# A change to a kernel

A Trainium2 kernel in raw Bass. Each change is traced through the code before it is run; then its result is given, and at the end why.

## The inputs

From the reference program:

~~~python
D_MODEL = 1024
BATCH = 1
SEQ = 256
DEPTH = 2
DEC_BATCH = 1
DEC_SEQ = 512
PAST_LEN = 128
PLE_DIM = 256
HG_WIDTH = D_MODEL // 2
HG_HEADS = 4
HG_DK = HG_WIDTH // HG_HEADS
HG_DV = HG_WIDTH // HG_HEADS
HG_CHUNK = 64
LB_FLOOR = 1e-30
DA_WIDTH = D_MODEL // 2
DA_HEADS = 4
DA_DV = DA_WIDTH // DA_HEADS
DA_DH = DA_DV // 2
Q_BLOCK = 128
D_FF = 2816
CONV_W = 3
ROPE_THETA = 10000.0
EPS = 1e-6
IN_COLS = 5 * HG_WIDTH + 3 * DA_WIDTH + 2 * D_MODEL
kernel_name = "hybrid_hgrn2_diffattn_encoder"
_drawn_inputs = setup_inputs
def setup_inputs(seed: int = 0) -> dict:
    key = jax.random.key(seed)
    ks = jax.random.split(key, 24)
    def nrm(k, shape, s):
        return s * jax.random.normal(k, shape, jnp.float32)
    def gain(k, shape):
        return 1.0 + 0.05 * jax.random.normal(k, shape, jnp.float32)
    return {
        "x_prompt": nrm(ks[0], (BATCH, SEQ, D_MODEL), 1.0),
        "x_sample": nrm(ks[1], (DEC_BATCH, DEC_SEQ, D_MODEL), 1.0),
        "p_prompt": nrm(ks[2], (DEPTH, BATCH, SEQ, PLE_DIM), 1.0),
        "p_sample": nrm(ks[3], (DEPTH, DEC_BATCH, DEC_SEQ, PLE_DIM), 1.0),
        "w_in": nrm(ks[4], (DEPTH, D_MODEL, IN_COLS), D_MODEL ** -0.5),
        "hgrn_lb_logits": nrm(ks[5], (DEPTH, 2, HG_WIDTH), 0.1),
        "hgrn_gnorm": gain(ks[6], (DEPTH, HG_DV)),
        "diff_lambda": nrm(ks[7], (DEPTH, 4, DA_DH), 0.1),
        "diff_subln": gain(ks[8], (DEPTH, DA_DV)),
        "w_branch_a": nrm(ks[9], (DEPTH, HG_WIDTH, D_MODEL), HG_WIDTH ** -0.5),
        "w_branch_b": nrm(ks[10], (DEPTH, DA_WIDTH, D_MODEL), DA_WIDTH ** -0.5),
        "w_out": nrm(ks[11], (DEPTH, D_MODEL, D_MODEL), D_MODEL ** -0.5),
        "norm_mix_pre": gain(ks[12], (DEPTH, D_MODEL)),
        "norm_mix_post": gain(ks[13], (DEPTH, D_MODEL)),
        "w_up": nrm(ks[14], (DEPTH, D_MODEL, 2 * D_FF), D_MODEL ** -0.5),
        "conv_w": nrm(ks[15], (DEPTH, CONV_W, 2 * D_FF), CONV_W ** -0.5),
        "conv_b": nrm(ks[16], (DEPTH, 2 * D_FF), 0.01),
        "w_down": nrm(ks[17], (DEPTH, D_FF, D_MODEL), D_FF ** -0.5),
        "norm_ffn_pre": gain(ks[18], (DEPTH, D_MODEL)),
        "norm_ffn_post": gain(ks[19], (DEPTH, D_MODEL)),
        "w_ple": nrm(ks[20], (DEPTH, PLE_DIM, D_MODEL), PLE_DIM ** -0.5),
        "w_ple_gate": nrm(ks[21], (DEPTH, D_MODEL, D_MODEL), D_MODEL ** -0.5),
        "norm_ple": gain(ks[22], (DEPTH, D_MODEL)),
    }
def setup_inputs(seed=0):
    import zlib
    import numpy as np
    out = dict(_drawn_inputs(seed))
    spreads = {}
    factors = {'hgrn_lb_logits': 21.666, 'conv_b': 5.339}
    for name, (base, spread) in spreads.items():
        noise = np.random.default_rng([zlib.crc32(name.encode()), seed]).standard_normal(out[name].shape)
        drawn = base * np.exp(spread * noise) if base else spread * noise
        out[name] = jnp.asarray(drawn.astype(out[name].dtype))
    for name, factor in factors.items():
        out[name] = (out[name] * factor).astype(out[name].dtype)
    return out
~~~

## The kernel

This version passes the check below. Parts that the changes do not touch are left out, as marked.

~~~python
import math
from contextlib import ExitStack
import concourse.bass as bass
from concourse import mybir
ALU = mybir.AluOpType
ACT = mybir.ActivationFunctionType
F32 = mybir.dt.float32
F32R = mybir.dt.float32r
U8 = mybir.dt.uint8
AX_X = mybir.AxisListType.X
P = 128
DEPTH = 2
TP, TS = 256, 512
T = TP + TS
NT = T // P
D = 1024
KD = D // P
HW = 512
NH = 4
DA_DH = 64
PLE = 256
FF = 2816
NFF = FF // P
EPS = 1e-6
LB_FLOOR = 1e-30
HALVES = ((0, TP), (TP, TS))
LEVELS = (1, 2, 4, 8, 16, 32, 64)
NL = len(LEVELS)
FW, BW = 0, 1
NEAR = ((2, 3), (3, 2), (4, 5), (5, 4), (0, 1), (1, 0))
FAR = ((FW, (2, 3), (4, 5)), (BW, (4, 5), (2, 3)))
N_AX = len(NEAR) + 6
SEQ_OF = [(0, TP)] * (TP // P) + [(TP, TS)] * (TS // P)
ISLOTS = 2048
HP, QR = P // 2, P // 4
GROUPS = ((0, 1), (2, 4), (5, 6), (3, 7))
TOKEN_U = 3
ZROWS = 6
IN_UNITS = [(0, TOKEN_U), (1, TOKEN_U)] + [(h, u) for h in range(NH) for u in range(3)] + [(2, TOKEN_U), (3, TOKEN_U)]\
    + [(None, u) for u in range(2 * NH)]
N_IN = len(IN_UNITS)
I0, I1 = 2, 14
DENSE = 15
# ... lines 44 to 50 stand in the diff
U_UP = 32
U_DN = 54
N_DN = 42
U_PE = U_DN + N_DN
U_PG = U_PE + 2
N_UNITS = U_PG + 4
HF = NFF // 2
HT = 3
TH = HT * P
TO = 512 - TH
N0 = 3
PRODUCTS = ("P1", "P5", "P6", "P2", "P7", "P3", "P4")
PLACE = {"B11": 0, "B21": 1, "T1": 2, "T2": 3, "T3": 4, "N4": 5, "B22": 6}
RAW_AT = {"B11": 0, "B21": 512, "T1": 1024, "T2": 1536, "T3": 0, "N4": 512, "B12": 1024, "B22": 1536}
TURNED = [(k, t) for k in ("S1", "S2", "S4", "S3") for t in range(HT)]
PSUM_SPLIT = tuple((t, 0) for t in range(HT, NT))
TURN_BANK = ((6, 7), (6, 7), (6, 7), (6, 7), (1, 3), (5, 7))
def spilled(j):
    return j < N0 or HF <= j < NFF - 1
CREDIT = 2
def lambda_init(l):
    return 0.8 - 0.6 * math.exp(-0.3 * l)
class Steps:
    def __init__(self, sem, names, credit=0):
        self.sem, self.names, self.n, self.credit = sem, list(names), len(names), credit
        self.index = {s: i for i, s in enumerate(self.names)}
        assert len(self.index) == self.n
        self.next = 0
    def step(self, name):
        assert self.names[self.next] == name, (self.names[self.next], name)
        self.next = (self.next + 1) % self.n
        return self.sem, 1
    def at(self, it, name):
        return it * self.n + (self.index[name] + 1 + self.credit)
    def before(self, it, name):
        return it * self.n + (self.index[name] + 1 + self.credit - self.n)
    def last(self, it):
        return self.at(it, self.names[-1])
def view(ap, offset, dims):
    return bass.AP(tensor=ap.tensor, offset=ap.offset + offset, ap=[list(ap.ap[0])] + [list(d) for d in dims])
def norm_names(engine, residual):
    out = []
    for s in range(NT + 2):
        r, n, h = s, s - 1, s - 2
        split = {"act": ([f"raw{h}_0"] if h < HT else []) + [f"hi{h}_0", f"raw{h}_1", f"hi{h}_1"],
                 "dve": [f"lo{h}_0", f"lo{h}_1"], "pool": [], "pe": []}[engine] if h >= 0 else []
# ... lines 97 to 112 left out
            out += {"act": [f"sqx{n}"], "dve": [f"hn{n}"], "pool": [f"mx{n}", f"rs{n}"], "pe": [f"tr{n}_0", f"tr{n}_1"]}[engine]
        if h >= 0:
            out += {"act": first_raws(h - 1) + [f"hi{h}_0", f"hi{h}_1"], "dve": [f"lo{h}_0", f"lo{h}_1"], "pool": [], "pe": []}[engine]
    return out + (first_raws(NT - 1) if engine == "act" else [])
def first_raws(t):
    return [f"raw{t}_{k}" for k in range(2) if t < HT or k] if t >= 0 else []
def first_bank(L, t, k):
    return (3, 5)[k] if (t % 2 if L == 0 else t in (2, 4)) else 6 + k
def tail_names(engine):
    out = []
    for s in range(NT + 3):
        r, n, h = s, s - 1, s - 3
        if r < NT:
            out += {"act": [f"sqd{i}" for i in range(HT, NT)] if r == HT else [], "dve": [f"ra{r}", f"rb{r}", f"rx{r}"],
                    "pool": [f"sy{r}", f"ry{r}"], "pe": []}[engine]
        if h >= 0:
            out += {"act": [f"hi{h}_0", f"hi{h}_1"], "dve": [f"lo{h}_0", f"lo{h}_1"], "pool": [], "pe": []}[engine]
        if 0 <= n < NT:
            out += {"act": [f"sqx{n}"], "dve": [f"hn{n}"], "pool": [f"mx{n}", f"rs{n}"], "pe": []}[engine]
        if h >= 0 and engine == "pe":
            out += [f"tr{h}_0", f"tr{h}_1"]
    return out
def product(n):
    q, i = divmod(n, 6)
    return q, 2 * i, 2 if i < 5 else 1
SUM_W = (2, 3, 4, 6)
FIRST_BANK = (0, 3, 0, 3, 0, 3, 0)
OPENS, ADDS = (0, 1, 3), (2, 4, 5, 6)
A_OF = ((0, 0), (1, 0), (0, 0), (0, 1), (0, 1), (1, 0), (1, 1))
A_SUM = {2: "S2", 4: "S3", 5: "S4"}
W_OF = ((0, 0), (1, 0), (1, 1), None, (0, 0), (1, 1), (1, 0))
STREAMED = [n for n in range(N_DN) if W_OF[n // 6]]
PIECES = len(STREAMED) + 2
def side_parts(h, s):
    first, slots = SIDE_STARTS[h], SLOTS[h]
    return [(DENSE + n // 8, n % 8) for n in range(first + sum(slots[:s]), first + sum(slots[:s + 1]))]
def side_halves(h, s):
    if s == PRE:
        return [(j, p // 4) for j, p in side_parts(h - 1, len(SLOTS[h]) - 1) if p % 4 == 3] if h else []
    return [(j, p // 4) for j, p in side_parts(h, s - 1) if p % 4 == 3]
def side_splits(h, s):
    return [j + 1 for j, p in side_parts(h, s) if p == 1]
COPIED = (*range(BLOCK_LEVEL), NL - 1)
def gla_names():
    act = ["km0", "dg"] + [f"km{l}" for l in range(1, NL)] + ["x7s", "x7p", "x8t", "x8s"]
    pe = ["diag"] + [f"lv{l}" for l in range(NL)] + ["lv7s", "lv7p", "lv8t", "lv8s", "o"]
    dve = []
    for l in range(NL):
        dve += [f"uk{l}", f"uq{l}"] + ([f"cp{l}"] if l in COPIED else [])
    dve += ["uk7", "uq7"]
    out = ["o", "ss", "on", "ab0", "ab1"]
    return act, dve, pe, out
def att_names():
    act, dve, pe = ["nb0", "e0_0", "e0_1"], ["mx0", "rc0", "lr0", "al0"], ["sc0"]
    for k in range(NT + 1):
        if k + 1 < NT:
            pe += [f"sc{k + 1}"]
            dve += [f"{x}{k + 1}" for x in ("mx", "rc", "lr", "al")]
        pe += [f"tra{k}", f"av{k}"] if k < NT else []
        act += ([f"oc{k - 1}"] if k else []) + ([f"nb{k + 1}", f"e{k + 1}_0", f"e{k + 1}_1"] if k + 1 < NT else []) + ([f"at{k}"] if k < NT else [])
    pe += ["tro0", "tro1"]
    act += ["sq", "ab0", "ab1"]
    dve += ["ss", "on"]
    return act, dve, pe
def build(nc, x_in, p_in, w_in, lb_logits, gnorm, lam_in, subln, w_a, w_b, w_out, n_mix_pre, n_mix_post,
          w_up, conv_p, w_down, n_ffn_pre, n_ffn_post, w_ple, w_ple_gate, n_ple, ident_in, masks_in,
          rope_in, out):
    with ExitStack() as ctx:
        place = [(nc.sbuf_base + 31) // 32 * 32]
        def put(name, shape, dt, offset=None):
            size = mybir.dt.size(dt)
            for s in shape[1:]:
                size *= s
            if offset is None:
                offset = place[0]
                place[0] += (size + 31) // 32 * 32
            return nc.alloc_sbuf_tensor_at(name, shape, dt, offset=offset), offset, offset + (size + 31) // 32 * 32
        def keep(name, shape, dt=F32):
            return put(name, shape, dt)[0]
        ident = keep("ident", [P, P])
        masks = keep("masks", [P, NL, P], U8)
        lbl = keep("lbl", [P, NH * 2 * DEPTH])
        lbtab = keep("lbtab", [P, DEPTH * NH * 6])
        laytab = keep("laytab", [P, DEPTH * 2])
        lay_now = keep("lay_now", [P, 2])
        lams = keep("lams", [P, 16])
        conv_all = keep("conv_all", [P, NFF, 8])
        gn_col = keep("gn_col", [P, 1])
        sl_col = keep("sl_col", [P, 1])
        ssx = keep("ssx", [P, NT])
        rsx = keep("rsx", [P, NT])
        ssy = keep("ssy", [P, 2 * NT])
        rsy = keep("rsy", [P, NT])
        msx = keep("msx", [P, NT])
        msy = keep("msy", [P, NT])
        half_neg = keep("half_neg", [P, NT])
        exp_ahead = keep("exp_ahead", [P, 1])
        st_g = keep("st_g", [P, 4, NT])
        st_t = keep("st_t", [P, 4, NT])
        mx = keep("mx", [P, 2, 2])
# ... lines 213 to 253 left out
        SQ1 = AT
        O1, ab1 = AX[:, 0:NT, :], view(AX[:], 0, [[1, T]])
# ... lines 256 to 293 left out
        GB, AB = (0, 1, 2), (3, 4, 5)
        JK = put("JK", [P, 512], F32, m_end - 2048)[0]
        ps = ctx.enter_context(nc.psum_tensor("ps", [P, 8, 512], F32))
        zT = nc.dram_tensor("zT", [(ZROWS * NH + 4 * NH) * P, T], F32, kind="Internal").ap()
        abD = nc.dram_tensor("abD", [2 * NH * P, T], F32, kind="Internal").ap()
        pD = nc.dram_tensor("pD", [NFF * P, T], F32, kind="Internal").ap()
        zN = nc.dram_tensor("zN", [T, NH * 2 * P], F32, kind="Internal").ap()
        def sem(name):
            return ctx.enter_context(nc.semaphore(name))
        const_ld = sem("constants_loaded")
        id_ld = sem("identity_loaded")
        s_pre = sem("first_row_loaded")
        const_ok = sem("constants_ready")
        lam_exp = sem("lambda_exponentials")
        waited = sem("waited")
        w_loaded = [sem("unit_loaded_slot0"), sem("unit_loaded_slot1")]
        w_hi = sem("unit_high_part")
        w_lo = sem("unit_low_part")
        warm_ok = sem("warm_operand_written")
        half_hi = sem("first_unit_first_half_high")
        half_lo = sem("first_unit_first_half_low")
        w_used = sem("unit_used")
        dn_ld = [sem(f"down_piece_loaded_{i}") for i in range(4)]
        bw_ld = [sem(f"down_quarters_loaded_{i}") for i in range(3)]
        s_x = [sem(f"x_tiles_loaded_{n}") for n in range(3)]
        s_x0 = [sem(f"first_x_loaded_{t}") for t in range(NT)]
        s_xm = sem("x_loaded_for_ple")
        s_wr = sem("rows_loaded")
        s_lay = sem("layer_constants_loaded")
        s_out = sem("x_stored")
        s_p = sem("p_loaded")
        z_st = [sem(f"projection_stored_{b}") for b in range(2)]
        z_mid = sem("projection_first_half")
        z_out = sem("projection_out_of_psum")
        z_tok = sem("token_first_bank_out_of_psum")
        z_quarter = sem("projection_first_quarter_stored")
        z_last = sem("last_projection_past_first_rows")
        ab_st = [sem("gla_head_stored"), sem("att_head_stored")]
        s_ab = sem("heads_loaded")
        s_fz, s_v, s_g, s_qk, s_vd = (sem(n) for n in ("gla_qf_loaded", "gla_v_loaded", "gla_g_loaded", "att_qk_loaded", "att_v_loaded"))
        p_st = [sem(f"product_stored_{u}") for u in range(2)]
        s_rl = [sem(f"products_loaded_{i}") for i in range(4)]
        s_gt = [sem("gates_loaded_0"), sem("gates_loaded_1")]
        def steps(name, names, credit=False):
            return Steps(sem(name), names, len(names) if credit else 0)
        lay_dve = steps("layer_dve", ["lay", "slw"])
        n1 = {e: steps(f"norm1_{e}", first_names(e)) for e in ("act", "dve", "pool", "pe")}
        nr = {e: steps(f"resnorm_{e}", norm_names(e, True)) for e in ("act", "dve", "pool", "pe")}
        ga, gd, gp, go = gla_names()
        G_gate = steps("gla_gates", ["silu_q", "silu_g", "sig", "sig_neg"])
        G_f = steps("gla_forget", ["f0", "f1"])
        G_key = steps("gla_keys", ["k0", "k1", "ks", "qp"])
        G_tot = steps("gla_totals", [f"tot{l + 1}" for l in range(NL)])
        G_act, G_dve, G_pe = steps("gla_act", ga), steps("gla_dve", gd), steps("gla_pe", gp)
        G_sq = steps("gla_squares", ["sq"])
        G_out = steps("gla_output", go)
        G_tro = steps("gla_turned", ["tro0", "tro1"])
        G_pool = steps("gla_pool", ["ms", "rs"])
        A_rope = steps("att_rope", ["cqk", "sqk", "radd"])
        ta, td, tp = att_names()
        A_act, A_dve, A_pe = steps("att_act", ta), steps("att_dve", td), steps("att_pe", tp)
        A_pool = steps("att_pool", ["ms", "rs"])
        A_table = steps("exponential_table", ["in"])
        ab_act = steps("ab_act", [f"h{c}" for c in range(KD)])
        ab_dve = steps("ab_dve", [f"l{c}" for c in range(KD)])
        br_pe = steps("br_pe", ["blk0", "blk1"])
        br_act = steps("br_act", [f"{k}{u}_{b}" for u in range(2) for b in range(2) for k in ("sg", "mh")])
        br_dve = steps("br_dve", [f"{k}{u}_{b}" for u in range(2) for b in range(2) for k in ("ta", "tb", "m", "ml")], True)
        wo_pe = steps("wo_pe", [f"a{c}_{t}" for c in range(2) for t in range(NT - 1)])
        wo_act = steps("wo_act", [f"sq{t}" for t in range(NT)])
        wo_dve = steps("wo_dve", [f"y{t}" for t in range(NT)])
        up_pe = steps("up_pe", [f"blk{j}" for j in range(N0)])
        up_act = steps("up_act", [f"{k}{j}" for j in range(NFF) for k in ("cg", "cv", "ge")])
        up_dve = steps("up_dve", [f"{k}{j}" for j in range(NFF) for k in
                                  ("g0l", "g1l", "g0r", "g1r", "v0l", "v1l", "v0r", "v1r", "pr")])
        row_dve = steps("turned_sums", [f"{k}_{t}" for t in range(HT) for k in ("S1", "S2", "S3")] + [f"S4_{t}" for t in range(HT)])
        row_act = steps("sums_high", [f"{k}_{t}" for k, t in TURNED])
        row_lo = steps("sums_low", [f"{k}_{t}" for k, t in TURNED])
        w_sum = steps("weight_sums", [f"{k}{j}" for j in range(N0, NFF) for k in ("T1", "T2", "T3", "N4")])
        in_row = steps("norm_turned_sums", [f"{k}_{t}" for t in range(HT) for k in ("S1", "S2", "S3")] + [f"S4_{t}" for t in range(HT)])
        in_row_hi = steps("norm_sums_high", [f"{k}_{t}" for k, t in TURNED])
        in_row_lo = steps("norm_sums_low", [f"{k}_{t}" for k, t in TURNED])
        in_w_sum = steps("in_weight_sums", [f"{k}{e}" for e in range(I0, I1) for k in ("T1", "T2", "T3", "N4")])
        in_parts = {e: ["B11B21", "T1", "B22", "T2"] if e == I0 else ["B22", "T1T2", "B11B21"] for e in range(I0, I1)}
        in_hi = steps("in_quarters_high", [f"{k}{e}" for e in range(I0, I1) for k in in_parts[e]])
        in_lo = steps("in_quarters_low", [f"{k}{e}" for e in range(I0, I1) for k in in_parts[e]])
        in_pe = steps("in_products", [f"{k}{e}" for e in range(I0, I1) for k in PRODUCTS[:-1]])
        in_act = steps("in_copies", [f"{k}_{e}" for e in range(I0, I1) for k in ("p1", "p5", "u2", "u3", "c21")])
        in_dve = steps("in_sums", [f"{k}_{e}" for e in range(I0, I1) for k in ("c11", "c22", "c12")])
        q_parts = {j: ["B11B21", "T1", "T2", "B22"] if j == N0 else ["B22", "T1T2", "B11B21"] for j in range(N0, NFF)}
        q_hi = steps("quarters_high", [f"{k}{j}" for j in range(N0, NFF) for k in q_parts[j]])
        q_lo = steps("quarters_low", [f"{k}{j}" for j in range(N0, NFF) for k in q_parts[j]])
        q_pe = steps("quarter_products", [f"{k}{j}" for j in range(N0, NFF) for k in PRODUCTS[:-1]])
        q_act = steps("quarter_copies", [f"{k}_{j}" for j in range(N0, NFF) for k in ("p1", "p5", "u2", "u3", "c21")])
        q_dve = steps("quarter_sums", [f"{k}_{j}" for j in range(N0, NFF) for k in ("c11", "c22", "c12")])
        s1_dve = steps("first_a_sums", [f"s{j}" for j in range(HF, NFF)])
        dn_pe = steps("dn_pe", [f"q{q}_{t}" for q in range(7) for t in range(HT - 1)])
        def copies_act(n):
            out = []
            for q, name, first in ((0, "s1", 5), (2, "s2", 17), (3, "s5", 23), (None, "sqc", 28)):
                if first <= n < first + HT:
                    out.append((q, name, n - first))
            if 32 <= n < 32 + HT:
                out.append((None, "sqc", HT + n - 32))
# ... lines 398 to 545 left out
        def _(sp):
# ... lines 547 to 579 left out
            for L in range(DEPTH):
                for j, (h, u) in enumerate(IN_UNITS):
# ... lines 582 to 585 left out
                    for head in range(1, NH):
                        first = SIDE_STARTS[head - 1] + sum(SLOTS[head - 1][:5])
# ... lines 588 to 621 left out
        def _(pe):
# ... lines 623 to 728 left out
            def gla_diagonal(it):
                pe.wait_ge(G_key.sem, G_key.at(it, "ks"))
                if it:
                    pe.wait_ge(G_out.sem, G_out.at(it - 1, "o"))
                for c in range(NT):
                    for r in range(4):
                        at, t0 = GB[1] * 512 + 256 + c * P + r * QR, c * P + r * QR
                        ins = mm(tile_rows(r, at, QR), KQ[:, t0:t0 + QR], Qb[:, t0:t0 + QR], start=True, stop=True)
                ins.then_inc(*G_pe.step("diag"))
            def tile_rows(r, at, n):
                return ps[r * n:(r + 1) * n, at // 512, at % 512:at % 512 + n]
            def gla_level(it, l):
# ... lines 741 to 744 left out
                else:
                    pe.wait_ge(G_key.sem, G_key.at(it, "qp"))
                    if it:
                        pe.wait_ge(G_out.sem, G_out.at(it - 1, "ab1"))
                odd = l % 2 and l < BLOCK_LEVEL
                for i, c in enumerate((2, 3, 4, 5, 0, 1) if odd else range(NT)):
# ... lines 751 to 755 left out
                    at = GB[1] * 512 + 256 + c * P if odd else GB[0] * 512 + c * P
# ... lines 757 to 762 left out
                ins.then_inc(*G_pe.step(f"lv{l}"))
            def gla_near(it):
                pe.wait_ge(G_dve.sem, G_dve.at(it, f"uq{NL - 1}"))
                for i, (s, t) in enumerate(NEAR):
# ... lines 767 to 769 left out
                    o = ps[:, GB[2], i * P:(i + 1) * P] if i < 4 else ps[:, GB[1], (i - 2) * P:(i - 1) * P]
                    ins = mm(o, KS[:, d, s * P:(s + 1) * P], QP[:, 1 - d, t * P:(t + 1) * P], start=True, stop=True)
                    if i in (3, 5):
                        ins.then_inc(*G_pe.step("lv7s" if i == 3 else "lv7p"))
            def gla_far_keys(it):
                pe.wait_ge(G_dve.sem, G_dve.at(it, "uk7"))
                pe.wait_ge(G_act.sem, G_act.at(it, "x7s"))
                for d, sources, _ in FAR:
                    for i, s in enumerate(sources):
                        ins = nc.tensor.transpose(ps[:, GB[2], (2 * d + i) * P:(2 * d + i + 1) * P], KS[:, d, s * P:(s + 1) * P], ident[:])
                ins.then_inc(*G_pe.step("lv8t"))
            def gla_out_chunk(c):
                return ps[:, GB[c // 4], (c % 4) * P:(c % 4 + 1) * P]
# ... lines 783 to 791 left out
            def gla_states(it):
                pe.wait_ge(G_act.sem, G_act.at(it, "x8t"))
                for d, sources, _ in FAR:
                    for i, s in enumerate(sources):
                        ins = mm(ps[:, GB[2], d * P:(d + 1) * P], KT[:, 2 * d + i, :], vN[:, s, :], start=(i == 0), stop=(i == 1))
                ins.then_inc(*G_pe.step("lv8s"))
            def gla_out_far(it):
# ... lines 799 to 803 left out
                ins.then_inc(*G_pe.step("o"))
            def out_transposes(dve_steps, pe_steps, it, o, banks):
                pe.wait_ge(dve_steps.sem, dve_steps.at(it, "on"))
# ... lines 807 to 810 left out
            def att_scores(it, q):
                k0, kn = SEQ_OF[q]
                if q == 0:
                    pe.wait_ge(A_rope.sem, A_rope.at(it, "radd"))
                    if it:
                        pe.wait_ge(A_act.sem, A_act.at(it - 1, "ab1"))
# ... lines 817 to 822 left out
            def att_turn_weights(it, q):
# ... lines 824 to 826 left out
                elif it:
                    pe.wait_ge(G_out.sem, G_out.at(it - 1, "ab0"))
# ... lines 829 to 867 left out
            def mixers(L, h):
                it = L * NH + h
                following = h + 1 < NH
# ... lines 871 to 890 left out
                side(TAIL)
# ... lines 892 to 895 left out
                side(TAIL + 1)
                gla_out_far(it)
                side(TAIL + 2)
                if following:
                    gla_diagonal(it + 1)
                    att_scores(it + 1, 0)
                side(TAIL + 3)
                out_transposes(G_out, G_tro, it, O1, (AB[2], GB[0]))
                side(TAIL + 4)
# ... lines 905 to 1185 left out
        def _(dve):
# ... lines 1187 to 1194 left out
            def done(c, it, name):
                dve.wait_ge(c.sem, c.at(it, name))
# ... lines 1197 to 1355 left out
            def gla_keys(it):
                done(G_gate, it, "sig_neg")
                if it:
                    done(G_pe, it - 1, "lv8t")
                for d in range(2):
                    c = 6 * it + 3 * d + 2
                    v.tensor_scalar(KS[:, d, :], FZ[:, 1 + d, :], lbtab[:, c:c + 1], None, ALU.mult).then_inc(*G_key.step(f"k{d}"))
                done(G_key, it, "k1")
                v.tensor_tensor(KQ[:], KS[:, 0, :], KS[:, 1, :], ALU.add).then_inc(*G_key.step("ks"))
            def gla_queries(it):
                done(G_f, it, "f1")
                if it:
                    done(G_pe, it - 1, "o")
                v.tensor_tensor(QP[:], view(Qb[:], 0, [[0, 2], [1, T]]), view(F[:], T, [[-T, 2], [1, T]]), ALU.mult).then_inc(*G_key.step("qp"))
            def level_halves(l):
                h = LEVELS[l]
                return h, T // h, [[T + h, 2], [2 * h, T // h // 2], [1, h]]
            def level_up_keys(it, l):
                (h, n, halves), (tot, at) = level_halves(l), totals[l]
                done(G_act, it, f"km{l}")
                if l:
                    done(G_tot, it, f"tot{l}")
                v.tensor_tensor(view(KS[:], 0, halves), view(KS[:], 0, halves),
                                view(tot[:], at + 1, [[n - 1, 2], [2, n // 2], [0, h]]), ALU.mult).then_inc(*G_dve.step(f"uk{l}"))
            def level_up_queries(it, l):
                (h, n, halves), (tot, at) = level_halves(l), totals[l]
                done(G_pe, it, f"lv{l}")
                v.tensor_tensor(view(QP[:], 0, halves), view(QP[:], 0, halves),
                                view(tot[:], at + n + 1, [[-(n + 1), 2], [2, n // 2], [0, h]]), ALU.mult).then_inc(*G_dve.step(f"uq{l}"))
            def far_up(it):
                G, (tot, at) = G_dve, totals[NL]
                ends = [[T + 3 * P, 2], [1, P]]
                done(G_pe, it, "lv7s")
                done(G_tot, it, f"tot{NL}")
                v.tensor_tensor(view(KS[:], 2 * P, ends), view(KS[:], 2 * P, ends),
                                view(tot[:], at + 3, [[NT + 1, 2], [0, P]]), ALU.mult).then_inc(*G.step("uk7"))
                v.tensor_tensor(view(QP[:], 2 * P, ends), view(QP[:], 2 * P, ends),
                                view(tot[:], at + NT + 3, [[1 - NT, 2], [0, P]]), ALU.mult).then_inc(*G.step("uq7"))
            def copy_level(it, l):
                G = G_dve
                if l == 0:
                    done(G_act, it, "dg")
                else:
                    done(G, it, f"cp{COPIED[COPIED.index(l) - 1]}")
                dve.sem_inc(waited, 1)
                odd = l % 2 and l < BLOCK_LEVEL
                v.copy_predicated(AT[:], view(masks[:], l * P, [[0, NT], [1, P]]),
# ... lines 1403 to 1410 stand in the diff
                if n == "cqk":
                    dve.wait_ge(s_qk, it * 80 + 80)
                    dve.wait_ge(s_wr, L * 80 + 16)
                if n == "radd":
                    done(A, it, "sqk")
                    v.tensor_tensor(QK[:], QK[:], QKs[:], ALU.add).then_inc(*A.step("radd"))
                else:
                    src, tab = (QK, 0) if n == "cqk" else (QKs, T)
                    v.tensor_tensor(src[:], src[:], view(rope[:], tab, [[0, 2], [1, T]]), ALU.mult).then_inc(*A.step(n))
            def att_max(it, n):
                A, p = A_dve, n % 2
                done(A_pe, it, f"sc{n}")
                v.tensor_reduce(mx[:, p, :], ps[:, AB[0]:AB[0] + 2, 0:SEQ_OF[n][1]], AX_X, ALU.max, negate=True).then_inc(*A.step(f"mx{n}"))
            def att_weights(it, q):
                A, p, kn = A_dve, q % 2, SEQ_OF[q][1]
                done(A_act, it, f"e{q}_1")
                if q >= 2:
                    done(A_act, it, f"oc{q - 2}")
                elif it:
                    done(A_act, it - 1, f"oc{NT - 2 + q}")
                v.reciprocal(rc[:, p, :], sm[:, p, :]).then_inc(*A.step(f"rc{q}"))
                done(A, it, f"rc{q}")
                v.scalar_tensor_tensor(lr[:, p:p + 1], sm[:, p, 0:1], rc[:, p, 1:2], lay_now[:, 0:1], ALU.mult, ALU.mult).then_inc(*A.step(f"lr{q}"))
                done(A, it, f"lr{q}")
                v.scalar_tensor_tensor(PR[:, p, 0, 0:kn], PR[:, p, 1, 0:kn], lr[:, p:p + 1], PR[:, p, 0, 0:kn],
                                       ALU.mult, ALU.add).then_inc(*A.step(f"al{q}"))
            def mixers(L, h):
                it = L * NH + h
                following = h + 1 < NH
                def side(s):
                    for j in side_splits(h, s):
                        low(unit(L, j))
                def att_first(it):
                    att_max(it, 0)
                    att_weights(it, 0)
                if h == 0:
                    att_first(it)
                side(PRE)
                for k in range(NL):
                    level_up_keys(it, k)
                    if k + 1 < NT:
                        att_max(it, k + 1)
                    if following and k == NL - 1:
                        att_rope(it + 1, L, "cqk")
                    level_up_queries(it, k)
                    if k in COPIED:
                        copy_level(it, k)
                    if k + 1 < NT:
                        att_weights(it, k + 1)
                    side(1 + k)
                done(A_act, it, "sq")
                v.tensor_reduce(st_t[:, 0, :], SQ2, AX_X, ALU.add).then_inc(*A_dve.step("ss"))
                if following:
                    att_rope(it + 1, L, "sqk")
                far_up(it)
                if following:
                    gla_forget(it + 1)
                done(A_pool, it, "rs")
                v.tensor_tensor(O2[:], O2[:], view(st_t[:], 2 * NT, [[1, NT], [0, P]]), ALU.mult).then_inc(*A_dve.step("on"))
                if following:
# ... lines 1471 to 1481 stand in the diff
                for k, n in ((0, 4), (1, 2)):
                    done(G_tro, it, f"tro{k}")
                    cols = slice(4 * k * P, (4 * k + n) * P)
                    v.scalar_tensor_tensor((ab1 if following else abT[:, NH - 1, :])[:, cols], ps[:, (AB[2], GB[0])[k], 0:n * P], gn_col[:],
                                           gT[:, it % 2, cols], ALU.mult, ALU.mult).then_inc(*G_out.step(f"ab{k}"))
                if following:
                    att_weights(it + 1, 0)
                for s in range(TAIL, len(SLOTS[h])):
                    side(s)
            for L in range(DEPTH):
                if L == 0:
                    for i in range(NT + 1):
                        if i < NT:
                            first_scaled(L, i)
                        if i == NT - 1:
                            in_sums(L, 0)
                        if i:
                            first_low(L, i - 1)
                        if i == 1:
                            low_halves(unit(L, 0))
                    low(unit(L, 1))
                in_sums(L, 1)
                in_sums(L, 2)
                for t in range(HT):
                    in_sum_turned(L, "S4", t)
                in_weight_sum(L, I0, "T1")
                in_quarter_low(L, I0, "B11", "B21")
                in_quarter_low(L, I0, "T1")
                for i in range(10):
                    in_sum_low(L, i)
                in_quarter_low(L, I0, "B22")
                in_weight_sum(L, I0, "T2")
                in_quarter_low(L, I0, "T2")
                in_weight_sum(L, I0, "T3")
                in_weight_sum(L, I0, "N4")
                in_sum_low(L, 10)
                in_quarter_low(L, I0, "T3", "N4")
                in_sum_low(L, 11)
                for e in range(I0, I1):
                    more = e + 1 < I1
                    if more:
                        in_weight_sum(L, e + 1, "T1")
                        in_quarter_low(L, e + 1, "B22")
                    if e > I0:
                        in_quarter_low(L, e, "T3", "N4")
                    if more:
# ... lines 1528 to 1585 left out
                for t in range(NT):
                    done(wo_act, L, f"sq{t}")
# ... lines 1588 to 1857 left out
                following = L + 1 < DEPTH
# ... lines 1859 to 1872 left out
                following = L + 1 < DEPTH
                gate_second(0)
                for s in range(1, 4):
                    gate_second(s)
                    last_x(s - 1)
                    if following and s > 1:
                        first_scaled(L + 1, s - 2)
                if following:
# ... lines 1881 to 1905 left out
        def _(pool):
            g = nc.gpsimd
            pool.wait_ge(const_ok, 1)
            def done(c, it, name):
                pool.wait_ge(c.sem, c.at(it, name))
            def rstd(c, it, out, ms, ss, width, m, r, n=1, col=0):
                pool.sem_inc(waited, 1)
                g.tensor_scalar(ms, ss, 1.0 / width, EPS, ALU.mult, ALU.add).then_inc(*c.step(m))
# ... lines 1914 to 1942 left out
            for L in range(DEPTH):
# ... lines 1944 to 1947 left out
                for h in range(NH):
                    it = L * NH + h
                    done(A_dve, it, "ss")
                    rstd(A_pool, it, st_t[:, 2, :], st_t[:, 1, :], st_t[:, 0, :], P, "ms", "rs", NT)
                    done(G_out, it, "ss")
                    rstd(G_pool, it, st_g[:, 2, :], st_g[:, 1, :], st_g[:, 0, :], P, "ms", "rs", NT)
                    if h + 1 < NH:
                        done(G_out, it, "on")
# ... lines 1956 to 1979 left out
        def _(act):
            a = nc.scalar.activation
            def done(c, it, name):
                act.wait_ge(c.sem, c.at(it, name))
# ... lines 1984 to 1996 left out
            def norm_stage(c, it, x, junk, residual=None, extra=None, x_ready=None, between=None):
# ... lines 1998 to 2006 left out
                for s in range(NT + 2):
# ... lines 2008 to 2010 left out
                    if r < NT and residual is not None:
# ... lines 2012 to 2014 left out
                        a(JK[:], ps[:, r, :], ACT.Square, scale=1.0 / 32, accum_out=ssy[:, NT + r:NT + r + 1]).then_inc(*c["act"].step(f"sqy{r}"))
                    if between:
                        between(s)
                    if 0 <= n < NT:
# ... lines 2019 to 2024 left out
                        a(junk(n), x[:, n, :].rearrange("p (k c) -> p k c", k=KD), ACT.Square, accum_out=ssx[:, n:n + 1]).then_inc(*c["act"].step(f"sqx{n}"))
# ... lines 2026 to 2036 left out
            def gla_silu(it):
                act.wait_ge(s_fz, it * 16 + 16)
                if it:
                    done(G_pe, it - 1, "diag")
# ... lines 2041 to 2050 left out
            def merge_keys(it, l):
                h = LEVELS[l]
                if l:
                    done(G_dve, it, f"uk{l - 1}")
                else:
                    done(G_key, it, "k1")
                a(KM[l % 2][:], view(KS[:], 0, [[2 * h, T // (2 * h)], [T + h, 2], [1, h]]), ACT.Copy).then_inc(*G_act.step(f"km{l}"))
            def gla_diagonal(it):
                if it:
                    done(G_out, it - 1, "ss")
                done(G_pe, it, "diag")
                a(AT[:], view(ps[:], GB[1] * 512 + 256, [[P, NT], [1, P]]), ACT.Copy).then_inc(*G_act.step("dg"))
# ... lines 2063 to 2161 left out
            def load_qf(L, h):
# ... lines 2163 to 2168 left out
                if h > 1:
                    done(G_out, it - 2, "ab1")
# ... lines 2171 to 2178 left out
            def load_v(L, h):
                it = L * NH + h
                unit_stored(L, head_unit(h, TOKEN_U))
                if h:
                    done(G_pe, it - 1, "o")
# ... lines 2184 to 2191 left out
            def heads_high(L, c):
                if c == NH - 1:
                    done(G_out, L * NH + NH - 1, "ab1")
                if c == KD - 1:
                    done(A_act, L * NH + NH - 1, "ab1")
                a(hT_hi[:, c, :], abT[:, c, :], ACT.Copy).then_inc(*ab_act.step(f"h{c}"))
            def mixers(L, h):
                it = L * NH + h
                following = h + 1 < NH
# ... lines 2201 to 2203 left out
                def side_store(s):
                    for j, b in side_halves(h, s):
                        store_out(L, j, b)
# ... lines 2207 to 2212 left out
                for k in range(NL):
# ... lines 2214 to 2218 left out
                        a(O2[:, k - 1, :], ps[:, AB[2], 0:P], ACT.Identity, scale=rc[:, (k - 1) % 2, 0:1]).then_inc(*A_act.step(f"oc{k - 1}"))
                    if k + 1 < NL:
                        merge_keys(it, k + 1)
                    side_store(1 + k)
                    if k + 1 < NT:
                        att_exponentials(it, k + 1)
                    if k < NT:
                        kn = SEQ_OF[k][1]
                        done(A_pe, it, f"tra{k}")
                        if k == 0 and it:
                            done(A_dve, it - 1, "ss")
                        a(At[:, k % 2, 0:kn], ps[:, AB[2], 0:kn], ACT.Copy).then_inc(*A_act.step(f"at{k}"))
                    side(1 + k)
                    if following and k == 2:
                        load_qf(L, h + 1)
                    if following and k == 5:
                        gla_silu(it + 1)
                done(A_act, it, f"oc{NT - 1}")
                a(SQ2, O2[:], ACT.Square).then_inc(*A_act.step("sq"))
                if following:
                    gla_sigmoids(it + 1)
                side_out(TAIL)
                act.wait_ge(ab_st[0], heads_stored(L, h))
                done(G_pe, it, "lv7s")
                a(AX[:, 0:4, :], ps[:, GB[2], :].rearrange("p (i t) -> p i t", t=P), ACT.Copy).then_inc(*G_act.step("x7s"))
                done(G_pe, it, "lv7p")
                a(AX[:, 4:6, :], ps[:, GB[1], 256:512].rearrange("p (i t) -> p i t", t=P), ACT.Copy).then_inc(*G_act.step("x7p"))
                side_store(TAIL)
                side(TAIL)
                side_out(TAIL + 1)
                for x, dst in (("t", KT), ("s", SV)):
                    done(G_pe, it, f"lv8{x}")
                    a(dst, view(ps[:], GB[2] * 512, [[P, 4 if x == "t" else 2], [1, P]]), ACT.Copy).then_inc(*G_act.step(f"x8{x}"))
                side_store(TAIL + 1)
                for k, n in ((0, 4), (1, 2)):
                    done(A_pe, it, f"tro{k}")
                    a((ab2 if following else abT[:, 2 * NH - 1, :])[:, 4 * k * P:(4 * k + n) * P], ps[:, AB[k], 0:n * P], ACT.Identity, scale=sl_col[:])\
                        .then_inc(*A_act.step(f"ab{k}"))
                if following:
                    done(A_act, it, "ab1")
                    act.dma_start(abD[(NH + h) * P:(NH + h + 1) * P, :], ab2).then_inc(ab_st[1], 16)
                else:
                    done(A_dve, it, "ss")
                    for b in range(2):
                        act.wait_ge(ab_st[b], heads_stored(L, h))
                    load_ab(0, NH - 1)
# ... lines 2265 to 2275 stand in the diff
                if following:
                    gla_diagonal(it + 1)
                    att_exponentials(it + 1, 0)
                side_store(TAIL + 3)
                if following:
                    load_v(L, h + 1)
                else:
                    unit_stored(L, N_IN - NH)
                    done(A_pe, it, f"av{NT - 1}")
                    done(G_pe, it, f"lv{NL - 1}")
                    for b in range(2):
                        load_gates(L, b)
                side(TAIL + 3)
                side_out(TAIL + 4)
                side_store(TAIL + 4)
                if following:
                    done(G_out, it, "ab1")
                    act.dma_start(abD[h * P:(h + 1) * P, :], ab1).then_inc(ab_st[0], 16)
                side(TAIL + 4)
                if following:
                    for j, b in side_halves(h + 1, PRE):
                        copy_out(L, j, b, (6, 7))
                        store_out(L, j, b)
                else:
                    act.wait_ge(s_ab, L * 32 + 32)
                    act.wait_ge(z_last, L + 1)
                    for c in range(KD // 2):
                        heads_high(L, c)
                    copy_out(L, N_IN - 1, 1, (6, 7))
                    store_out(L, N_IN - 1, 1)
            def first_squares(L, n):
                if L:
                    done(*fin_rows(L - 1, n), f"x{n}")
                else:
                    act.wait_ge(s_x0[n], 16)
                if n > 1:
                    done(n1["act"], L, f"sqx{n - 2}")
                a(hw[n % 2][:], XM[:, n, :], ACT.Square, accum_out=ssx[:, n:n + 1]).then_inc(*n1["act"].step(f"sqx{n}"))
            def first_high(L, h):
                for k in range(2):
                    done(n1["pe"], L, f"tr{h}_{k}")
                    a(hT_hi[:, 4 * k:4 * k + 4, h * P:(h + 1) * P],
                      ps[:, first_bank(L, h, k), :].rearrange("p (k t) -> p k t", k=4), ACT.Copy).then_inc(*n1["act"].step(f"hi{h}_{k}"))
            def first_raw(L, t):
                for k in range(2) if t < HT else (1,):
                    done(n1["dve"], L, f"lo{t}_{k}")
# ... lines 2322 to 2328 left out
            for L in range(DEPTH):
# ... lines 2330 to 2402 left out
                merge_keys(L * NH, 0)
# ... lines 2404 to 2431 left out
                for t in range(NT):
# ... lines 2433 to 2438 left out
                    else:
                        done(wo_act, L, f"sq{t - 1}")
                    a(JK[:], ps[:, t, :], ACT.Square, scale=1.0 / 32, accum_out=ssy[:, t:t + 1]).then_inc(*wo_act.step(f"sq{t}"))
                high(unit(L, U_WO + 3))
                def wo_bank(t):
                    if t == 0:
                        done(wo_act, L, f"sq{NT - 1}")
# ... lines 2446 to 2630 left out
                def residual(s, between=None):
                    r, n, h = s, s - 1, s - 3
                    for i in range(HT, NT) if r == HT else ():
# ... lines 2634 to 2641 left out
                        a(JK2[:], ps[:, i - HT, :], ACT.Square, scale=1.0 / 32, accum_out=ssy[:, i:i + 1]).then_inc(*f2["act"].step(f"sqd{i}"))
# ... lines 2643 to 2649 left out
                    if 0 <= n < NT:
# ... lines 2651 to 2653 left out
                        a(hb[n % 2], XM[:, n, :], ACT.Square, accum_out=ssx[:, n:n + 1]).then_inc(*f2["act"].step(f"sqx{n}"))
# ... lines 2655 to 2662 left out
                for n in range(N_DN):
# ... lines 2664 to 2680 left out
                    for q, k, t in copies_act(n):
# ... lines 2682 to 2699 left out
                        a(JK2[:], src, ACT.Square, scale=1.0 / 32, accum_out=ssy[:, c:c + 1]).then_inc(*dn_act.step(squared))
# ... lines 2701 to 2753 left out
                def gate_square(c, t):
# ... lines 2755 to 2759 left out
                    a(JK2[:], E[c][:, t, :], ACT.Square, scale=1.0 / 32, accum_out=ssy[:, c * NT + t:c * NT + t + 1]).then_inc(*pg_act.step(f"q{c}_{t}"))
# ... lines 2761 to 2852 left out
~~~

## The check

Each version is built for the chip and then run in the instruction-level simulator with its race detector on. The run must end, and the outputs must be finite and agree with the reference within bounds. A version can fail by a data race, a semaphore race, a deadlock, NaN or inf, wrong values, a read of memory that it has not written, or a refusal by the build. The simulator fills memory that was never written with NaN and refuses most reads of bytes that still belong to an earlier tile.

## Change 1, to the kernel above

~~~diff
--- before.py
+++ after.py
@@ -44,7 +44,7 @@
 PRE, TAIL = 0, 1 + NL
 BLOCK_LEVEL = 4
 WARM = (32, 8)
-SLOTS = ((0, 2, 2, 2, 2, 2, 2, 1, 1, 0, 2, 0, 2),) * (NH - 1) + ((0, 2, 2, 2, 2, 2, 1, 1, 1, 0, 1, 2, 2),)
+SLOTS = ((0, 2, 2, 2, 2, 2, 2, 1, 1, 0, 1, 1, 2),) * NH
 SIDE_STARTS = [sum(sum(s) for s in SLOTS[:h]) for h in range(NH)]
 U_BR = 24
 U_WO = 28
@@ -1403,8 +1403,9 @@
                                   view(ps[:], GB[1] * 512 + 256 if odd else GB[0] * 512, [[P, NT], [1, P]]))\
                     .then_inc(*G.step(f"cp{l}"))
             def gla_output(it):
+                done(G_pe, it, "o")
+                v.tensor_copy(O1[:], view(ps[:], GB[0] * 512, [[P, NT], [1, P]])).then_inc(*G_out.step("o"))
                 done(G_sq, it, "sq")
-                v.tensor_copy(O1[:], view(ps[:], GB[0] * 512, [[P, NT], [1, P]])).then_inc(*G_out.step("o"))
                 v.tensor_reduce(st_g[:, 0, :], SQ1[:], AX_X, ALU.add).then_inc(*G_out.step("ss"))
             def att_rope(it, L, n):
                 A = A_rope
@@ -1471,11 +1472,12 @@
                     gla_keys(it + 1)
                     att_rope(it + 1, L, "radd")
                 gla_output(it)
+                if following:
+                    att_max(it + 1, 0)
                 done(G_pool, it, "rs")
                 done(G_out, it, "o")
                 v.tensor_tensor(O1, O1, view(st_g[:], 2 * NT, [[1, NT], [0, P]]), ALU.mult).then_inc(*G_out.step("on"))
                 if following:
-                    att_max(it + 1, 0)
                     gla_queries(it + 1)
                 else:
                     done(A_pe, it, "tro1")
@@ -2265,11 +2267,11 @@
                     load_ab(NH, NH - 1)
                 side(TAIL + 1)
                 side_out(TAIL + 2)
-                if following:
-                    merge_keys(it + 1, 0)
                 side_store(TAIL + 2)
                 done(G_pe, it, "o")
                 a(SQ1[:], view(ps[:], GB[0] * 512, [[P, NT], [1, P]]), ACT.Square).then_inc(*G_sq.step("sq"))
+                if following:
+                    merge_keys(it + 1, 0)
                 exponential_table(it)
                 side(TAIL + 2)
                 side_out(TAIL + 3)
~~~

### Trace

1. Hunks, in order.
   - Hunk 1: `SLOTS` is one row for all four heads, which moves side parts between slots (units 15 to 23, side banks 6 and 7).
   - Hunk 2, DVE `gla_output`: the copy of `ps` banks 0 and 1 to `O1` now waits `G_pe` "o" and stands before `done(G_sq, it, "sq")`.
   - Hunk 3: `att_max(it + 1, 0)` moves ahead of `done(G_pool, it, "rs")`; it reads banks 3 and 4 and writes `mx`.
   - Hunk 4, ACT: `merge_keys(it + 1, 0)` moves after the Square that signals "sq"; it reads `KS` and writes `KM[0]`.

2. Slot sums. The new row is 0+2·6+1+1+0+1+1+2 = 18. The old rows were 18 for heads 0 to 2, and 0+10+1+1+1+0+1+2+2 = 18 for head 3. `SIDE_STARTS` stays 0, 18, 36, 54. The last part is 71, so unit 15+8 = 23, p = 7, and `U_BR = 24` still follows. `sum(SLOTS[head - 1][:5])` stays 8. The step names do not depend on this table.

3. Where do parts move? With h = 0, part 15 (p = 7) goes from slot 10 to 11, so its copy moves from `TAIL+3` to `TAIL+4`. With h = 1, part 33 (p = 1) goes to slot 11 with its split. With h = 2, part 51 (p = 3) likewise goes to slot 11. With h = 3, part 65 goes to slot 6, and part 67 (p = 3) to slot 8, with its copy at slot 9. PE, ACT and DVE all derive their places from the same functions, so producers and consumers move together. The body of `side` on PE and the slot waits are left out; nothing printed contradicts the new places.

4. Can the later copy for h = 0 block PE? PE runs `side(TAIL + 3)`, then `out_transposes`, then `side(TAIL + 4)`. ACT reaches `side_out(TAIL + 4)` after `att_exponentials(it + 1, 0)`, which needs the scores PE issued before `side(TAIL + 3)` and DVE's `att_max`. PE's earlier work needs none of the later ACT copy, so there is no circle here.

5. Hunk 3: could DVE hang in `att_max(it + 1, 0)` before "on"? It waits `A_pe` "sc0" of it+1. PE issues that after `gla_diagonal(it + 1)`, which waits `G_key` "ks" (issued by DVE in `gla_keys`, earlier) and `G_out` "o" of it (also earlier). `att_scores` waits "radd", earlier on DVE, and `A_act` "ab1", which ACT issues before "sq". "mx0" of it+1 follows "on" of it in `A_dve`, as before. It terminates.

6. Hunk 4: the `G_act` order is "x8s" of it, then "km0", then "dg". `merge_keys` still precedes ACT's `gla_diagonal(it + 1)`, and "k1" comes from `gla_keys` ahead of `gla_output`. DVE first needs "km0" in the next `mixers`. The order survives.

7. Hunk 2: which waits went with the move? ACT's Square is `done(G_pe, it, "o")` and then a read of `view(ps[:], GB[0] * 512, [[P, NT], [1, P]])`, 768 columns: all of bank 0 and columns 0 to 255 of bank 1, 128 partitions. The DVE copy reads exactly the same view. Formerly "sq" stood between them. Now both wait only for `G_pe` "o" of the same it, so at it = 0, once PE signals "o", either may start while the other runs.

8. Is a read beside a read harmless? Bytes do not conflict, but the Trainium skill's PSUM page says ScalarE-read with VectorE-read on one bank and quadrant raises `PSUM_COLLISION`, even on the same bytes, with wrong data read. Banks 0 and 1 in all four quadrants are shared, and no other semaphore orders the two: `SQ1` is consumed only by the later `tensor_reduce`, and "sq" is waited after the copy.

9. A second consequence. PE `gla_diagonal(it + 1)` waits `G_out` "o". It writes from `GB[1] * 512 + 256`, so bank 1 columns 256 to 511, then bank 2. "o" used to imply "sq"; now it does not. PE may write bank 1 while ACT still squares columns 0 to 255 of it. Other waits on that path are "ks", "radd" and `A_act` "ab1", all before "sq" on ACT. For h = 0, 1, 2 this is unordered too, a TensorE write against a ScalarE read in one bank.

10. Byte hazards elsewhere: PE's bank 0 transposes wait "on", which follows `G_pool` "rs", then "ss", then "sq"; ACT's overwrite of `AT` waits "ss". Those remain ordered.

11. Weighing: no deadlock is found, and the slot table balances. The first fault is step 8, present in every head from it = 0 and not removed by any wait; step 9 repeats it with a write at the next head. The forecast is a race report on PSUM banks 0 and 1 between the ACT Square and the DVE copy.

Verdict before the run: it fails with a data race (chance of passing: 10 in 100).

### Result

The version failed with a data race.

~~~text
PsumBankConflict: PSUM bank conflict (core 0): Activation READ(ps) and the earlier DVE READ(ps) both use PSUM bank 0, partitions 0-31, and nothing orders them: the earlier instruction is DVE instruction #273 and engine Activation is only synchronized with DVE instructions through #268.
Prior Instruction I-17808 : DVE TensorCopy wait:S[gla_pe]>=13 out=[dt.float32@AX_96_set:[[1536, 128], [1, 768]]] in=[dt.float32@ps_set:[[4096, 128], [1, 768]]]  update:S[gla_output]++1
Current Instruction I-23779 : ACT Activation wait:S[gla_pe]>=13 out=[dt.float32@AT_91_set:[[768, 128], [1, 768]]] in=[dt.float32@ps_set:[[4096, 128], [1, 768]], 0, 1, 0] func=ActivationFunctionType.Square  update:S[gla_squares]++1
~~~

## Trying a fix

Step 8 found it: DVE #273, the `O1` copy, and the ACT Square both wait `gla_pe` >= 13 and read bank 0. The Square must wait for the copy, which keeps the copy early. Step 9's `gla_diagonal` must then wait for "sq".

~~~diff
--- before.py
+++ after.py
@@ -731,4 +731,5 @@
                 if it:
                     pe.wait_ge(G_out.sem, G_out.at(it - 1, "o"))
+                    pe.wait_ge(G_sq.sem, G_sq.at(it - 1, "sq"))
                 for c in range(NT):
                     for r in range(4):
@@ -2270,4 +2271,5 @@
                 side_store(TAIL + 2)
                 done(G_pe, it, "o")
+                done(G_out, it, "o")
                 a(SQ1[:], view(ps[:], GB[0] * 512, [[P, NT], [1, P]]), ACT.Square).then_inc(*G_sq.step("sq"))
                 if following:
~~~

The order becomes PE "o", DVE copy, ACT Square, then the next diagonal, so banks 0 and 1 never have two of these at once. No circle appears: the copy stands before `att_max`, and the Square before `merge_keys` and ACT's `gla_diagonal`. Step counts stay the same. The remaining risk is a left-out place that took "o" to imply "sq", or a side wait upset by the new `SLOTS`; both seem small. Chance of passing: 84 in 100.

The patched version passed the check.

The run confirms that the order copy, Square, next diagonal builds and passes with the new `SLOTS`; no chip run was made. The patch cures both faults by semaphores and gives up the overlap of the copy and the Square. The waits for `G_pe` "o" on ACT and `G_out` "o" in PE's `gla_diagonal` are now implied by the added ones. The `gla_diagonal` hunk was not tested alone, so its need is not proven by a run.

## Why change 1 failed

Two engines may not access one PSUM bank and quadrant together, reads included. Before the change `done(G_sq, it, "sq")` ahead of the copy kept the two reads apart, and made "o" stand for both of them when PE waited for it.

The fault is not only the check's: the Trainium skill's PSUM page reports that such reads, where they overlap in time, raise `PSUM_COLLISION` and mostly return wrong data. This kernel on a chip: not run.

The trace in hindsight. The forecast of the trace was right; steps 7 and 8 decided it.

Step 9's second fault follows from the printed waits, but no run reported it. The patched version closes it with a wait for "sq" in PE's `gla_diagonal`.

Step 9's sentence on other waits is wrong in detail: "ks" and "radd" are signalled by DVE, not ACT, and "radd" and "ab1" are waits of `att_scores`, which PE runs after `gla_diagonal`. None of the three waits for "sq", so the step's conclusion does not change.

Steps 3 and 4 lean on left-out bodies of `side`. The patched version keeps the new `SLOTS`, the earlier `att_max` and the later `merge_keys`, which settles those doubts for the check.

To carry over. When a PSUM access, read or write, moves ahead of a wait on another engine's access, check whether that wait was the only order between the two in any shared bank and quadrant, and whether a third engine took the moved access's signal to cover both.
